# A change to a kernel

A Trainium2 kernel in Tile. Each change is traced through the code before it is run; then its result is given, and at the end why.

## The inputs

From the reference program:

~~~python
D_MODEL = 4096
BATCH = 1
SEQ = 256
DEPTH = 1
GRID_W = 64
CTX_LEN = 256
D_MIX = D_MODEL
W_CONV = D_MIX // 4
W_REC = D_MIX // 4
W_ATT = D_MIX - W_CONV - W_REC
CONV_K = 31
REC_HEADS = 8
REC_BLOCK = W_REC // REC_HEADS
REC_CONV_K = 4
REC_C = 8.0
ATT_HEAD_DIM = 128
ATT_HEADS = W_ATT // ATT_HEAD_DIM
WIN_H = 8
WIN_W = 16
SPLIT_SIZES = (W_CONV, W_CONV, W_CONV, W_REC, W_REC, W_ATT, W_ATT, W_ATT, W_ATT)
N_IN = sum(SPLIT_SIZES)
EPS = 1e-6
kernel_name = "hybrid_conv_rglru_natten_prefix_dit"
_first_inputs = setup_inputs
_narrow_inputs = setup_inputs
~~~

The reference program's inputs, by name, type and shape:

~~~text
x: float32 [1, 256, 4096]
c: float32 [1, 4096]
ctx: float32 [1, 256, 4096]
c_ctx: float32 [4096]
w_ada: float32 [1, 4096, 12288]
b_ada: float32 [1, 12288]
norm_g: float32 [1, 4096]
w_in: float32 [1, 4096, 13312]
conv_w: float32 [1, 31, 1024]
conv_b: float32 [1, 1024]
ln_g: float32 [1, 1024]
ln_b: float32 [1, 1024]
w_pw: float32 [1, 1024, 1024]
b_pw: float32 [1, 1024]
rconv_w: float32 [1, 2, 4, 1024]
rconv_b: float32 [1, 2, 1024]
w_r: float32 [1, 2, 8, 128, 128]
b_r: float32 [1, 2, 1024]
w_i: float32 [1, 2, 8, 128, 128]
b_i: float32 [1, 2, 1024]
lam: float32 [1, 2, 1024]
rpb: float32 [1, 16, 15, 31]
w_out: float32 [1, 4096, 4096]
final_g: float32 [4096]
~~~

## The kernel

This version passes the check below.

~~~python
from contextlib import ExitStack
import numpy as np
import concourse.bass as bass
import concourse.tile as tile
from concourse import mybir
from concourse.masks import make_identity
from concourse._compat import with_exitstack
F32 = mybir.dt.float32
F32R = mybir.dt.float32r
AF = mybir.ActivationFunctionType
ALU = mybir.AluOpType
AX = mybir.AxisListType
PSUM = bass.MemoryType.PSUM
P = 128
D = 4096
KT = D // P
T = 256
EPS = 1e-6
SCALE = P ** -0.5
C_VAL, C_GLU, C_AG, C_RX, C_RG, C_Q, C_K, C_V, C_CG = (
    0, 1024, 2048, 3072, 4096, 5120, 7168, 9216, 11264)
BLOCKS = [1, 2, 3, 3, 3, 4, 4, 4, 4, 4]
PAIRED = 8
NPG, NRAW, NHI = 75, 3, 3
HELD = 12
HP = 200000
ADA_A, ADA_B, CAP = 2.15, 1.2, 4.0
G1, G2, G3 = 0.4, 0.3, 0.4
REC1 = (1, 2, 4, 6, 8)
ORDER = "c0 c1 a0 a1 a2 n a3".split()
@with_exitstack
def tile_hybrid_layer(ctx: ExitStack, tc: tile.TileContext, x, c, cctx_tok, c_ctx, w_ada, b_ada,
                      norm_g, w_in, conv_w, conv_b, ln_g, ln_b, w_pw, b_pw, rconv_w, rconv_b,
                      w_r, b_r, w_i, b_i, lam, rpb, w_out, final_g, masks, out):
    nc = tc.nc
    cp = ctx.enter_context(tc.tile_pool(name="cp", bufs=1))
    wp = ctx.enter_context(tc.tile_pool(name="wp", bufs=2))
    sp = ctx.enter_context(tc.tile_pool(name="sp", bufs=6))
    pg = ctx.enter_context(tc.tile_pool(name="pg", bufs=NPG))
    pp = ctx.enter_context(tc.tile_pool(name="pp", bufs=1, space=PSUM))
    uid = [0]
    off = [0]
    hp = lambda: tc.high_priority(offset=off[0])
    bg = {"q": [], "rate": lambda w: 0.0, "credit": 0.0}
    def background(weight):
        bg["credit"] = min(bg["credit"] + bg["rate"](weight), CAP)
        while bg["q"] and bg["credit"] >= 2.0:
            bg["credit"] -= 2.0
            bg["q"].pop(0)()
    def page(shape, dt=F32, name="pg"):
        uid[0] += 1
        return pg.tile(shape, dt, name=f"{name}_{uid[0]}", tag="pg", bufs=NPG)
    def bank(tag, name):
        uid[0] += 1
        return pp.tile([P, 512], F32, name=f"{name}_{uid[0]}", tag=tag, bufs=5 if tag == "g" else 3)
    def small(n, name):
        uid[0] += 1
        return sp.tile([P, n], F32, name=f"{name}_{uid[0]}", tag="small", bufs=8)
    wada = w_ada[0].rearrange("(k p) n -> p k n", p=P)
    win = w_in[0].rearrange("(k p) n -> p k n", p=P)
    wout = w_out[0].rearrange("(k p) n -> p k n", p=P)
    wpw = w_pw[0].rearrange("(k p) n -> p k n", p=P)
    V, A, S, G = nc.vector, nc.scalar, nc.sync, nc.gpsimd
    ident = cp.tile([P, P], F32, name="ident")
    make_identity(nc, ident)
    cols = cp.tile([P, 5, P], F32, name="cols")
    where = {}
    q128 = lambda v: v.rearrange("(r q) -> r q", q=P)
    cw_rows = conv_w[0].rearrange("k (t q) -> (k t) q", q=P)
    groups = [
        [("c", q128(c[0])), ("c_ctx", q128(c_ctx)), ("norm_g", q128(norm_g[0]))],
        [("b_ada", q128(b_ada[0])), ("ln_g", q128(ln_g[0])), ("b_pw", q128(b_pw[0])),
         ("rcb", rconv_b[0].rearrange("d (t q) -> (d t) q", q=P))],
        [("cw0", cw_rows[0:128])],
        [("cw1", cw_rows[128:248]), ("conv_b", q128(conv_b[0]))],
        [("ln_b", q128(ln_b[0])), ("rcw", rconv_w[0].rearrange("d j (t q) -> (d j t) q", q=P)),
         ("lam", lam[0].rearrange("d (t q) -> (d t) q", q=P)),
         ("b_i", b_i[0].rearrange("d (t q) -> (d t) q", q=P)),
         ("b_r", b_r[0].rearrange("d (t q) -> (d t) q", q=P))],
    ]
    def load_group(gi):
        t = page([P, P], name="rows")
        r = 0
        for name, ap in groups[gi]:
            n = ap.shape[0]
            A.dma_start(t[r:r + n], ap)
            where[name] = (gi, r)
            r += n
        ps = bank("aux", "psc")
        nc.tensor.transpose(ps[:, :r], t[:r], ident[:r, :r])
        V.tensor_copy(cols[:, gi, :r], ps[:, :r])
    def col(name, i, n=1):
        gi, r = where[name]
        return cols[:, gi, r + i:r + i + n]
    load_group(0)
    load_group(1)
    warm = cp.tile([P, 1], F32, name="warm")
    A.activation(warm, ident[:, 0:1], AF.Exp)
    scol = cp.tile([P, 64], F32, name="scol")
    cc64 = cols[:, 0, 0:64]
    V.tensor_scalar(scol, cc64, -80.0, None, ALU.max)
    A.activation(scol, scol, AF.Exp, scale=-1.0)
    V.tensor_scalar(scol, scol, 1.0, None, ALU.add)
    V.reciprocal(scol, scol)
    V.tensor_mul(scol, scol, cc64)
    cpad = [page([P, 16, 32], name="cpad") for _ in range(2)]
    for i in range(2):
        G.memset(cpad[i], 0.0)
        for s in range(2):
            V.tensor_copy(cpad[i][:, :, s:s + 1],
                          scol[:, 32 * s + 16 * i:32 * s + 16 * i + 16].rearrange("p (k o) -> p k o", o=1))
    sel = cp.tile([P, 2], F32, name="sel")
    for s in range(2):
        V.reduce_sum(sel[:, s:s + 1], ident[:, s:P:32], axis=AX.X)
    mask = cp.tile([P, 2, 64], F32, name="mask")
    A.dma_start(mask, masks)
    ones = cp.tile([P, 1], F32, name="ones")
    G.memset(ones, 1.0)
    tiny = cp.tile([P, 1], F32, name="tiny")
    G.memset(tiny, 1e-30)
    modG = cp.tile([P, KT, 2], F32, name="modG")
    modS = cp.tile([P, KT, 2], F32, name="modS")
    gcol = cp.tile([P, KT], F32, name="gcol")
    adas = [page([P, 512], name="adas") for _ in range(2)]
    junk = page([P, 512], name="junk")
    for t in adas + [junk]:
        G.memset(t, 0.0)
    gacc = [cp.tile([P, 512], F32, name=f"gacc{i}") for i in range(2)]
    def accumulate(k, w, n, which):
        for b in which:
            a, s = gacc[b][:, :n], scol[:, 32 * b + k:32 * b + k + 1]
            if k == 0:
                V.tensor_scalar(a, w, s, None, ALU.mult)
            else:
                V.scalar_tensor_tensor(a, w, s, a, ALU.mult, ALU.add)
    def ada_units(k0, s, parts=(0, 1), on_vector=False):
        def fin_(part, st):
            srcs = gacc
            if st is not None:
                srcs = [adas[part]]
                V.tensor_copy(adas[part][:, :s * P], st["ps"][:, :s * P])
            sums = small(8, "sums").rearrange("p (k o) -> p k o", o=2)
            for b, src in enumerate(srcs):
                pm = bank("aux", "psm")
                for i in range(s):
                    nc.tensor.transpose(pm[:, i * P:(i + 1) * P], src[:, i * P:(i + 1) * P], ident)
                if st is None:
                    V.reduce_sum(sums[:, :s, b:b + 1], pm[:, :s * P].rearrange("p (k n) -> p k n", n=P), axis=AX.X)
                else:
                    V.reduce_sum(sums[:, :s], pm[:, :s * P].rearrange("p (k q o) -> p k o q", q=4, o=32)[:, :, 0:2],
                                 axis=AX.X)
            dst = (modG if part == 0 else modS)[:, k0:k0 + s, :]
            ba = col("b_ada", (KT if part == 0 else 0) + k0, s)[:, :, None].to_broadcast([P, s, 2])
            V.tensor_add(dst, sums[:, :s], ba)
            if part == 0:
                V.scalar_tensor_tensor(dst, dst, 1.0, col("norm_g", k0, s)[:, :, None].to_broadcast([P, s, 2]),
                                       ALU.add, ALU.mult)
        units = []
        for part in parts:
            c0 = (D if part == 0 else 0) + k0 * P
            st = {}
            if on_vector:
                def unit(kg, c0=c0):
                    raw = wp.tile([P, 4, 512], F32, name="raw", tag="raw", bufs=NRAW)
                    S.dma_start(raw[:, :, :s * P], wada[:, kg:kg + 4, c0:c0 + s * P])
                    with hp():
                        for j in range(4):
                            accumulate(kg + j, raw[:, j, :s * P], s * P, (0, 1))
                def fin(part=part):
                    with hp():
                        fin_(part, None)
                units += [lambda kg=kg, u=unit: u(kg) for kg in range(0, KT, 4)] + [fin]
                continue
            W = s * P
            kk = 16 // s // 4 * 4
            def unit(kg, W=W, kk=kk, c0=c0, st=st):
                if "ps" not in st:
                    st["ps"] = bank("aux", "psa")
                raw = wp.tile([P, kk, W], F32, name="raw", tag="raw", bufs=NRAW)
                S.dma_start(raw, wada[:, kg:kg + kk, c0:c0 + W])
                with hp():
                    for j in range(kk):
                        k = kg + j
                        q = k % 4
                        nc.tensor.matmul(st["ps"][32 * q:32 * q + 32, :W], cpad[k // 16][:, k % 16, :], raw[:, j, :],
                                         start=(k < 4), stop=(k >= KT - 4))
            units += [lambda kg=kg, u=unit: u(kg) for kg in range(0, KT, kk)]
            def fin(part=part, st=st):
                with hp():
                    fin_(part, st)
            units.append(fin)
        return units
    gated = set()
    def g_units():
        units = []
        for oc in range(8):
            st = {}
            def unit(kg, oc=oc, st=st):
                raw = wp.tile([P, 4, 512], F32, name="raw", tag="raw", bufs=NRAW)
                S.dma_start(raw, wada[:, kg:kg + 4, 2 * D + 512 * oc:2 * D + 512 * oc + 512])
                st["a"] = gacc[oc % 2]
                with hp():
                    for j in range(4):
                        s = scol[:, kg + j:kg + j + 1]
                        if kg + j == 0:
                            V.tensor_scalar(st["a"], raw[:, j], s, None, ALU.mult)
                        else:
                            V.scalar_tensor_tensor(st["a"], raw[:, j], s, st["a"], ALU.mult, ALU.add)
            def fin(oc=oc, st=st):
                pm = bank("aux", "psg")
                for j in range(4):
                    nc.tensor.matmul(pm[:, j:j + 1], st["a"][:, j * P:(j + 1) * P], ones, start=True, stop=True)
                V.tensor_add(gcol[:, 4 * oc:4 * oc + 4], pm[:, 0:4], col("b_ada", 2 * KT + 4 * oc, 4))
                gated.add(oc)
            units += [lambda kg=kg, u=unit: u(kg) for kg in range(0, KT, 4)]
            units.append(fin)
        return units
    def rsqrt(y, v, t):
        A.activation(y, v, AF.Sqrt)
        V.reciprocal(y, y)
        V.tensor_mul(t, y, y)
        V.tensor_mul(t, t, v)
        V.tensor_scalar(t, t, -0.5, 1.5, ALU.mult, ALU.add)
        V.tensor_mul(y, y, t)
    ss = cp.tile([P, 4, 8], F32, name="ss")
    X = {}
    toks = [cctx_tok[0, 0:P], cctx_tok[0, P:2 * P], x[0, 0:P], x[0, P:2 * P]]
    xp = {}
    def load_x(cc):
        for tt in range(4):
            xp[tt, cc] = page([P, 512], name="xp")
            S.dma_start(xp[tt, cc], toks[tt][:, cc * 512:(cc + 1) * 512])
    for cc in range(8):
        load_x(cc)
    for cc in range(8):
        if cc < 2:
            *us, fin = ada_units(0, BLOCKS[0], parts=(cc,))
            for u in us:
                u()
            if cc == 0:
                fin()
        for tt in range(4):
            A.activation(junk, xp[tt, cc], AF.Square, accum_out=ss[:, tt, cc:cc + 1])
        pst = []
        for j in range(4):
            ps = bank("g", "pst")
            for tt in range(4):
                nc.tensor.transpose(ps[:, tt * P:(tt + 1) * P], xp[tt, cc][:, j * P:(j + 1) * P], ident)
            pst.append(ps)
        for j in range(4):
            X[cc * 4 + j] = xp[j, cc]
            V.tensor_copy(xp[j, cc], pst[j])
    off[0] = HP
    with hp():
        rst = cp.tile([P, 4], F32, name="rst")
        V.reduce_sum(rst, ss, axis=AX.X)
        ms, mt = small(4, "ms"), small(4, "mt")
        V.tensor_scalar(ms, rst, 1.0 / D, EPS, ALU.mult, ALU.add)
        rsqrt(rst, ms, mt)
        psr = bank("aux", "psR")
        for tt in range(4):
            nc.tensor.transpose(psr[:, tt * P:(tt + 1) * P], rst[:, tt:tt + 1].to_broadcast([P, P]), ident)
        R = page([P, 512], name="R")
        V.tensor_copy(R, psr)
    fin()
    CH, LH = {}, {}
    def make_h(k):
        h = page([P, 512], name="h")
        CH[k] = page([P, 2, T], F32R, name="ch")
        LH[k] = page([P, 2, T], F32R, name="lh")
        for s, dst in ((1, CH[k]), (0, LH[k])):
            sl = slice(0, T) if s == 1 else slice(T, 2 * T)
            V.scalar_tensor_tensor(h[:, sl], X[k][:, sl], modG[:, k, s:s + 1], R[:, sl], ALU.mult, ALU.mult)
            A.activation(dst[:, 0], h[:, sl], AF.Identity, bias=modS[:, k, s:s + 1])
            V.scalar_tensor_tensor(dst[:, 1], h[:, sl], modS[:, k, s:s + 1], dst[:, 0].bitcast(F32),
                                   ALU.add, ALU.subtract)
        del X[k]
    def weights(view, ks, c0):
        for i in range(0, len(ks), 4):
            kp = ks[i:i + 4]
            raw = wp.tile([P, 4, 512], F32, name="raw", tag="raw", bufs=NRAW)
            S.dma_start(raw[:, :len(kp)], view[:, kp[0]:kp[0] + len(kp), c0:c0 + 512])
            for o in range(0, len(kp), 2):
                n = min(2, len(kp) - o)
                hi = wp.tile([P, 2, 512], F32R, name="hi", tag="hi", bufs=NHI)
                lo = wp.tile([P, 2, 512], F32R, name="lo", tag="lo", bufs=NHI)
                with hp():
                    A.copy(hi[:, :n], raw[:, o:o + n])
                    V.tensor_sub(lo[:, :n], raw[:, o:o + n], hi[:, :n].bitcast(F32))
                yield kp[o:o + n], hi, lo
    def gemm_cm(view, ks, c0, movs):
        nb = 2 * len(movs)
        banks = [bank("g", "gcm") for _ in range(nb)]
        for kp, wh, wl in weights(view, ks, c0):
            for nt in range(4):
                for j, k in enumerate(kp):
                    last = k == ks[-1]
                    seq = [(wh, m, 0) for m in range(len(movs))] + [(wh, m, 1) for m in range(len(movs))] + \
                          [(wl, m, 0) for m in range(len(movs))]
                    for qi, (w, m, part) in enumerate(seq):
                        r = nt * len(movs) + m
                        first = k == ks[0] and qi < len(movs) and r % 2 == 0
                        nc.tensor.matmul(banks[r // 2][:, (r % 2) * T:(r % 2) * T + T],
                                         w[:, j, nt * P:(nt + 1) * P], movs[m][k][:, part],
                                         start=first, stop=last and qi >= 2 * len(movs), skip_group_check=True)
            background(len(movs))
        return banks
    def gemm_tm(view, ks, c0, stats, end=True):
        banks = [bank("g", "gtm") for _ in stats]
        for kp, wh, wl in weights(view, ks, c0):
            for b, (src, t0) in enumerate(stats):
                for j, k in enumerate(kp):
                    hh, hl = src[k][:, 0, t0:t0 + P], src[k][:, 1, t0:t0 + P]
                    first = k == ks[0]
                    last = end and k == ks[-1]
                    nc.tensor.matmul(banks[b], hh, wh[:, j], start=first, stop=False)
                    nc.tensor.matmul(banks[b], hh, wl[:, j], start=False, stop=False)
                    nc.tensor.matmul(banks[b], hl, wh[:, j], start=False, stop=last)
            background(len(stats) / 2)
        return banks
    hbi = cp.tile([P, 16], F32, name="hbi")
    hbr = cp.tile([P, 16], F32, name="hbr")
    nbr = cp.tile([P, 16], F32, name="nbr")
    p4 = cp.tile([P, 16], F32, name="p4")
    n4 = cp.tile([P, 16], F32, name="n4")
    hlb = cp.tile([P, 8], F32, name="hlb")
    hpw = cp.tile([P, 8], F32, name="hpw")
    def columns():
        V.tensor_scalar(hbi, col("b_i", 0, 16), 0.5, None, ALU.mult)
        V.tensor_scalar(hbr, col("b_r", 0, 16), 0.5, None, ALU.mult)
        V.tensor_scalar(nbr, col("b_r", 0, 16), -1.0, None, ALU.mult)
        V.tensor_scalar(hlb, col("ln_b", 0, 8), 0.5, None, ALU.mult)
        V.tensor_scalar(hpw, col("b_pw", 0, 8), 0.5, None, ALU.mult)
        lm = col("lam", 0, 16)
        sA, sB, sC, sD = (small(16, "sfp") for _ in range(4))
        V.tensor_scalar(sA, lm, -1.0, None, ALU.mult)
        V.tensor_tensor(sA, sA, lm, ALU.min)
        A.activation(sA, sA, AF.Exp)
        V.tensor_scalar(sB, sA, 2.0, None, ALU.add)
        V.reciprocal(sB, sB)
        V.tensor_mul(sB, sA, sB)
        V.tensor_mul(sC, sB, sB)
        V.tensor_scalar(sD, sC, 1.0 / 19, 1.0 / 17, ALU.mult, ALU.add)
        for n in (15, 13, 11, 9, 7, 5, 3, 1):
            V.tensor_mul(sD, sD, sC)
            V.tensor_scalar(sD, sD, 1.0 / n, None, ALU.add)
        V.tensor_mul(sD, sD, sB)
        V.tensor_scalar(sD, sD, 2.0, None, ALU.mult)
        V.tensor_scalar(sA, lm, -1.0, 0.0, ALU.mult, ALU.max)
        V.tensor_add(sD, sD, sA)
        V.tensor_scalar(p4, sD, 4.0, None, ALU.mult)
        V.tensor_scalar(n4, sD, -4.0, None, ALU.mult)
    rec = []
    def ybs(n):
        return acc[("r", n // 4), n % 4 // 2 * 2][:, (n % 2) * T:(n % 2) * T + T]
    def recurrence(n):
        if not rec:
            rec.extend([page([P, 512], name="rec") for _ in range(3)] for _ in range(2))
            rec.extend(page([P, 2, 2, P], name="gw") for _ in range(2))
        Xr = acc[("r", n // 4), n % 4]
        x3 = Xr.rearrange("p (s t) -> p s t", s=2)
        gw = rec[2 + n % 2]
        for d in range(2):
            G.dma_start(gw[:, d, 0], w_r[0, d, n])
            G.dma_start(gw[:, d, 1], w_i[0, d, n])
        cis = (n, 8 + n)
        for d in range(2):
            xc = rec[d][0]
            tap = lambda j: col("rcw", (d * 4 + j) * 8 + n)
            xc3 = xc.rearrange("p (s t) -> p s t", s=2)
            V.tensor_scalar(xc, Xr, tap(3 if d == 0 else 0), col("rcb", cis[d]), ALU.mult, ALU.add)
            for s in (1, 2, 3):
                if d == 0:
                    o, i_, w = xc3[:, :, s:], x3[:, :, :T - s], tap(3 - s)
                else:
                    o, i_, w = xc3[:, :, :T - s], x3[:, :, s:], tap(s)
                V.scalar_tensor_tensor(o, i_, w, o, ALU.mult, ALU.add)
        prs = []
        for d in range(2):
            xc, e, ti = rec[d]
            ci = cis[d]
            pr = bank("aux", "pr")
            nc.tensor.matmul(pr, gw[:, d, 0], xc, start=True, stop=True)
            pi = bank("aux", "pi")
            nc.tensor.matmul(pi, gw[:, d, 1], xc, start=True, stop=True)
            A.activation(ti, pi, AF.Tanh, bias=hbi[:, ci:ci + 1], scale=0.5)
            A.activation(e, pr, AF.Relu, bias=nbr[:, ci:ci + 1], scale=-1.0)
            A.activation(pr, pr, AF.Tanh, bias=hbr[:, ci:ci + 1], scale=0.5)
            prs.append(pr)
        for d in range(2):
            xc, e, ti = rec[d]
            A.activation(e, e, AF.Exp, scale=-1.0)
            A.activation(prs[d], prs[d], AF.Abs)
            V.scalar_tensor_tensor(ti, ti, 1.0, xc, ALU.add, ALU.mult)
            V.scalar_tensor_tensor(e, prs[d], 1.0, e, ALU.add, ALU.mult)
        for d in range(2):
            xc, e, ti = rec[d]
            ci = cis[d]
            A.activation(xc, e, AF.Exp, scale=n4[:, ci:ci + 1])
            A.activation(e, e, AF.Tanh, scale=p4[:, ci:ci + 1])
            A.activation(prs[d], xc, AF.Square)
        for d in range(2):
            e = rec[d][1]
            V.scalar_tensor_tensor(e, prs[d], 1.0, e, ALU.add, ALU.mult)
        for d in range(2):
            e = rec[d][1]
            A.activation(e, e, AF.Sqrt, bias=tiny)
        for d in range(2):
            a, e, ti = rec[d]
            V.scalar_tensor_tensor(ti, e, 0.5, ti, ALU.mult, ALU.mult)
            if d == 0:
                V.tensor_tensor_scan(e, a, ti, 0.0, ALU.mult, ALU.add)
            else:
                for s, init in ((0, 0.0), (1, e[:, 0:1])):
                    sl = slice(s * T, s * T + T)
                    V.tensor_tensor_scan(e[:, sl][:, ::-1], a[:, sl][:, ::-1], ti[:, sl][:, ::-1], init,
                                         ALU.mult, ALU.add)
        V.tensor_add(ybs(n), rec[0][1][:, T:], rec[1][1][:, T:])
    acc = {}
    side = [lambda n=n: recurrence(n) for n in range(8)]
    def aside(n=1):
        for _ in range(n):
            if side:
                side.pop(0)()
    def spill(banks, key):
        for i, b in enumerate(banks):
            with hp():
                if (key, i) not in acc:
                    acc[key, i] = page([P, 512], name="acc")
                    A.copy(acc[key, i], b)
                else:
                    V.tensor_add(acc[key, i], acc[key, i], b)
    starts = [sum(BLOCKS[:i]) for i in range(len(BLOCKS))]
    done = set()
    aq = []
    bi = 1
    while bi < len(BLOCKS):
        if bi < PAIRED:
            aq += ada_units(starts[bi], BLOCKS[bi])
        else:
            pe = ada_units(starts[bi], BLOCKS[bi]) + [lambda bi=bi: done.add(bi)]
            bi += 1
            pe += ada_units(starts[bi], BLOCKS[bi], parts=(0,))
            ve = ada_units(starts[bi], BLOCKS[bi], parts=(1,), on_vector=True)
            for i, u in enumerate(pe):
                aq.append(u)
                n = len(ve) * (i + 1) // len(pe) - len(ve) * i // len(pe)
                aq += ve[len(ve) * i // len(pe):][:n]
        aq.append(lambda bi=bi: done.add(bi))
        bi += 1
    gq = g_units()
    bg["q"] = aq + gq
    bg["rate"] = lambda w: ADA_A * w - ADA_B if len(done) + 1 < len(BLOCKS) else G1 * w
    with hp():
        for k in range(BLOCKS[0]):
            make_h(k)
    chunks = [("r", 0), ("k", 0), ("v", 0), ("k", 1), ("v", 1), ("k", 2), ("v", 2), ("k", 3), ("r", 1), ("v", 3)]
    for bi, s in enumerate(BLOCKS):
        k0 = starts[bi]
        ks = list(range(k0, k0 + s))
        more = bi + 1 < len(BLOCKS)
        if not more:
            chunks = sorted(chunks, key=lambda u: u[0] != "r")
        for ci, (kind, i) in enumerate(chunks):
            if kind == "r":
                bk = gemm_cm(win, ks, C_RX + 512 * i, [CH, LH])
            elif kind == "k":
                bk = gemm_cm(win, ks, C_K + 512 * i, [CH])
            else:
                bk = gemm_tm(win, ks, C_V + 512 * i, [(CH, 0), (CH, P), (LH, 0), (LH, P)])
            spill(bk, (kind, i))
            if ci == 8 and more:
                while bi + 1 not in done:
                    bg["q"].pop(0)()
                with hp():
                    for k in range(k0 + s, k0 + s + BLOCKS[bi + 1]):
                        make_h(k)
            if bi == 1 and ci < 3:
                load_group(2 + ci)
            if bi == 2 and ci == 0:
                columns()
            if not more and ci in REC1:
                aside()
    def cw(tap, t):
        r = tap * 8 + t
        return col("cw0", r) if r < 128 else col("cw1", r - 128)
    ALLK = list(range(KT))
    MIX = {}
    def split_mix(k, src):
        MIX[k] = page([P, 2, T], F32R, name="mix")
        A.copy(MIX[k][:, 0], src)
        V.tensor_sub(MIX[k][:, 1], src, MIX[k][:, 0].bitcast(F32))
    def silu2(b):
        t = page([P, 512], name="sil")
        with hp():
            A.activation(t, b, AF.Tanh, scale=0.5)
            V.scalar_tensor_tensor(t, t, 1.0, b, ALU.add, ALU.mult)
        return t
    atts = []
    def attention(h, q, kl, cg):
        i = h % 4
        kc = acc[("k", h // 4), i // 2][:, (i % 2) * T:(i % 2) * T + T]
        if h in (0, 4):
            atts.append([page([P, 6, 64], name="B"), page([P, 512], name="pr"), page([P, 512], name="pr")])
        B3, *Ps = atts[h % len(atts)]
        for rl in range(2):
            G.dma_start(B3[64 * rl:64 * rl + 64],
                        bass.AP(tensor=rpb.tensor, offset=rpb.offset + h * 465 + (5 - rl) * 31 - 48,
                                ap=[[1, 64], [31, 6], [1, 64]]))
        G.tensor_mul(B3, B3, mask[:, 0:1].to_broadcast([P, 6, 64]))
        G.tensor_add(B3, B3, mask[:, 1:2].to_broadcast([P, 6, 64]))
        B = B3.rearrange("p a b -> p (a b)")
        for qt in range(2):
            ps = bank("aux", "sc")
            qq = q[:, qt * P:(qt + 1) * P]
            nc.tensor.matmul(ps[:, :T], qq, kc, start=True, stop=True)
            nc.tensor.matmul(ps[:, T:], qq, kl, start=True, stop=True)
            off = P * (1 - qt)
            V.tensor_add(ps[:, T:], ps[:, T:], B[:, off:off + T])
            nm, sm = small(1, "nm"), small(1, "sm")
            V.reduce_max(nm, ps, axis=AX.X, negate=True)
            A.activation(Ps[qt], ps, AF.Exp, bias=nm, accum_out=sm)
            V.reciprocal(sm, sm)
            V.tensor_scalar(Ps[qt], Ps[qt], sm, None, ALU.mult)
        pt = []
        for kp in range(2):
            ps = bank("aux", "pt")
            for kt in range(2):
                for qt in range(2):
                    nc.tensor.transpose(ps[:, kt * T + qt * P:kt * T + qt * P + P],
                                        Ps[qt][:, (2 * kp + kt) * P:(2 * kp + kt + 1) * P], ident)
            pt.append(ps)
        for kp in range(2):
            A.copy(Ps[kp], pt[kp])
        ps = bank("aux", "y")
        for kt in range(4):
            nc.tensor.matmul(ps[:, :T], acc[("v", h // 4), kt][:, i * P:(i + 1) * P],
                             Ps[kt // 2][:, (kt % 2) * T:(kt % 2) * T + T], start=(kt == 0), stop=(kt == 3))
        cg4 = cg.rearrange("p (r c) -> p r c", c=64)
        V.scalar_tensor_tensor(cg4, cg4, 0.5, ps[:, :T].rearrange("p (r c) -> p r c", c=64)[:, :, ::-1],
                               ALU.mult, ALU.mult)
        split_mix(16 + h, cg)
    def att_group(g):
        kl, q, cg = [], [], []
        for b in gemm_cm(win, ALLK, C_K + 512 * g, [LH]):
            t = page([P, 2, T], name="kl")
            with hp():
                A.copy(t.rearrange("p a b -> p (a b)"), b)
            kl += [t[:, 0], t[:, 1]]
        aside()
        for b in gemm_cm(win, ALLK, C_Q + 512 * g, [LH]):
            t = page([P, 2, T], name="q")
            with hp():
                A.mul(t.rearrange("p a (r c) -> p (a r) c", c=64)[:, :, ::-1],
                      b.rearrange("p (r c) -> p r c", c=64), SCALE)
            q += [t[:, 0], t[:, 1]]
        aside()
        for b in gemm_cm(win, ALLK, C_CG + 512 * g, [LH]):
            t = silu2(b).rearrange("p (a b) -> p a b", a=2)
            cg += [t[:, 0], t[:, 1]]
        aside()
        for i in range(4):
            attention(4 * g + i, q[i], kl[i], cg[i])
    upad, cv = {}, {}
    def conv_in(g):
        vals = []
        for b in gemm_cm(win, ALLK, C_VAL + 512 * g, [LH]):
            t = page([P, 512], name="val")
            with hp():
                A.mul(t, b, 0.5)
            vals.append(t)
        aside()
        for bi, b in enumerate(gemm_cm(win, ALLK, C_GLU + 512 * g, [LH])):
            t = page([P, 512], name="glu")
            with hp():
                A.activation(t, b, AF.Tanh, scale=0.5)
            for j in range(2):
                n = 4 * g + 2 * bi + j
                upad[n] = page([P, T + 30], name="upad")
                G.memset(upad[n][:, 0:15], 0.0)
                G.memset(upad[n][:, T + 15:T + 30], 0.0)
                V.scalar_tensor_tensor(upad[n][:, 15:T + 15], t[:, j * T:j * T + T], 1.0,
                                       vals[bi][:, j * T:j * T + T], ALU.add, ALU.mult)
        aside()
    def conv(n):
        if n % 2 == 0:
            cv[n // 2] = page([P, 2, T], name="cv")
        o = cv[n // 2][:, n % 2]
        V.tensor_scalar(o, upad[n][:, 0:T], cw(0, n), col("conv_b", n), ALU.mult, ALU.add)
        for tap in range(1, 31):
            V.scalar_tensor_tensor(o, upad[n][:, tap:tap + T], cw(tap, n), o, ALU.mult, ALU.add)
    SH = {}
    def conv_ln():
        om = page([P, P], name="om")
        G.memset(om, 1.0 / 1024)
        pm = bank("aux", "mu")
        for n in range(8):
            nc.tensor.matmul(pm[:, :T], om, cv[n // 2][:, n % 2], start=(n == 0), stop=(n == 7))
        t1, t2 = page([P, 2, T], name="lnt"), page([P, 2, T], name="lnt")
        mu, rs, var, tv = t1[:, 0], t1[:, 1], t2[:, 0], t2[:, 1]
        A.copy(mu, pm[:, :T])
        for m in range(4):
            V.tensor_sub(cv[m], cv[m], mu[:, None, :].to_broadcast([P, 2, T]))
        pv = bank("aux", "var")
        sq = page([P, 2, T], name="sq")
        for n in range(8):
            A.activation(sq[:, n % 2], cv[n // 2][:, n % 2], AF.Square)
            nc.tensor.matmul(pv[:, :T], om, sq[:, n % 2], start=(n == 0), stop=(n == 7))
        V.tensor_scalar(var, pv[:, :T], EPS, None, ALU.add)
        rsqrt(rs, var, tv)
        for n in range(8):
            o = cv[n // 2][:, n % 2]
            th = sq[:, n % 2]
            V.scalar_tensor_tensor(o, o, col("ln_g", n), rs, ALU.mult, ALU.mult)
            A.activation(th, o, AF.Tanh, bias=hlb[:, n:n + 1], scale=0.5)
            V.tensor_scalar(o, o, col("ln_b", n), None, ALU.add)
            V.scalar_tensor_tensor(o, th, 1.0, o, ALU.add, ALU.mult)
            SH[n] = page([P, 2, T], F32R, name="sh")
            A.copy(SH[n][:, 0], o)
            V.tensor_sub(SH[n][:, 1], o, SH[n][:, 0].bitcast(F32))
    bg["rate"] = lambda w: G2 * w
    for step in ORDER:
        if step[0] == "a":
            att_group(int(step[1]))
        elif step[0] == "c":
            conv_in(int(step[1]))
            side += [lambda n=n: conv(n) for n in range(4 * int(step[1]), 4 * int(step[1]) + 4)]
        elif step[0] == "n":
            aside(16)
            conv_ln()
        else:
            aside(int(step[1]))
    for g in range(2):
        for bi, b in enumerate(gemm_cm(win, ALLK, C_RG + 512 * g, [LH])):
            t = silu2(b)
            for j in range(2):
                n = 4 * g + 2 * bi + j
                yb = ybs(n)
                V.scalar_tensor_tensor(yb, t[:, j * T:j * T + T], 0.5, yb, ALU.mult, ALU.mult)
                split_mix(8 + n, yb)
    PW = []
    for g in range(2):
        for bi, b in enumerate(gemm_cm(wpw, list(range(8)), 512 * g, [SH])):
            t = page([P, 512], name="pw")
            for j in range(2):
                n = 4 * g + 2 * bi + j
                with hp():
                    V.tensor_scalar(t[:, j * T:j * T + T], b[:, j * T:j * T + T], 0.25, hpw[:, n:n + 1],
                                    ALU.mult, ALU.add)
            PW.append(t)
    for g in range(2):
        for bi, b in enumerate(gemm_cm(win, ALLK, C_AG + 512 * g, [LH])):
            t = silu2(b)
            pw = PW[2 * g + bi]
            V.tensor_mul(pw, pw, t)
            for j in range(2):
                split_mix(4 * g + 2 * bi + j, pw[:, j * T:j * T + T])
    korder = list(range(16, 32)) + list(range(8, 16)) + list(range(8))
    bg["rate"] = lambda w: G3 * w
    s2 = cp.tile([P, 2, 8], F32, name="s2")
    Y = {}
    for oc in range(8):
        c0 = oc * 512
        xr = []
        for tt in range(2):
            t = page([P, 512], name="xr")
            G.dma_start(t, x[0, tt * P:(tt + 1) * P, c0:c0 + 512])
            xr.append(t)
        fg = page([P, 512], name="fg")
        G.dma_start(fg, final_g[c0:c0 + 512][None, :].to_broadcast([P, 512]))
        gl = page([P, 512], name="gl")
        def gate():
            while oc not in gated:
                bg["q"].pop(0)()
            pgl = bank("aux", "pgl")
            for j in range(4):
                nc.tensor.transpose(pgl[:, j * P:(j + 1) * P],
                                    gcol[:, 4 * oc + j:4 * oc + j + 1].to_broadcast([P, P]), ident)
            A.copy(gl, pgl)
        def row(tt, b):
            y = Y[tt, oc] = page([P, 512], name="y")
            with hp():
                V.tensor_mul(y, b, gl)
                V.tensor_add(y, y, xr[tt])
                A.activation(xr[tt], y, AF.Square, accum_out=s2[:, tt, oc:oc + 1])
            V.tensor_mul(y, y, fg)
        if oc < 7:
            bk = gemm_tm(wout, korder, c0, [(MIX, 0), (MIX, P)])
            gate()
            for tt in range(2):
                row(tt, bk[tt])
            continue
        gate()
        bk = gemm_tm(wout, korder[:-HELD], c0, [(MIX, 0), (MIX, P)], end=False)
        held = []
        for i in range(KT - HELD, KT, 2):
            kp = korder[i:i + 2]
            raw = wp.tile([P, 4, 512], F32, name="raw", tag="raw", bufs=NRAW)
            S.dma_start(raw[:, 0:2], wout[:, kp[0]:kp[0] + 2, c0:c0 + 512])
            for j, k in enumerate(kp):
                hi, lo = page([P, 512], F32R, name="hh"), page([P, 512], F32R, name="hl")
                with hp():
                    A.copy(hi, raw[:, j])
                    V.tensor_sub(lo, raw[:, j], hi.bitcast(F32))
                held.append((k, hi, lo))
        for tt in range(2):
            for k, hi, lo in held:
                m = MIX[k][:, :, tt * P:(tt + 1) * P]
                nc.tensor.matmul(bk[tt], m[:, 0], hi, start=False, stop=False)
                nc.tensor.matmul(bk[tt], m[:, 0], lo, start=False, stop=False)
                nc.tensor.matmul(bk[tt], m[:, 1], hi, start=False, stop=k == korder[-1])
            row(tt, bk[tt])
            with hp():
                rf, ms, mt = small(1, "rf"), small(1, "ms"), small(1, "mt")
                V.reduce_sum(rf, s2[:, tt], axis=AX.X)
                V.tensor_scalar(ms, rf, 1.0 / D, EPS, ALU.mult, ALU.add)
                rsqrt(rf, ms, mt)
            for o in range(8):
                y = Y[tt, o]
                if o % 3 == 2:
                    A.mul(y, y, rf)
                else:
                    V.tensor_scalar(y, y, rf, None, ALU.mult)
                S.dma_start(out[0, tt * P:(tt + 1) * P, o * 512:(o + 1) * 512], y)
_INS = ["x", "c", "ctx", "c_ctx", "w_ada", "b_ada", "norm_g", "w_in", "conv_w", "conv_b", "ln_g", "ln_b",
        "w_pw", "b_pw", "rconv_w", "rconv_b", "w_r", "b_r", "w_i", "b_i", "lam", "rpb", "w_out", "final_g"]
def _window():
    qc = 63 - np.arange(P) % 64
    start = np.clip(qc - 8, 0, 48)
    kc = np.arange(64)
    inside = (kc[None, :] >= start[:, None]) & (kc[None, :] < start[:, None] + 16)
    return np.stack([inside, np.where(inside, 0.0, -1e30)], axis=1).astype(np.float32)
def kernel(**inputs):
    import concourse.bacc as _bacc
    from concourse.bass_utils import run_bass_kernel_spmd as _run
    nc = _bacc.Bacc("TRN2", target_bir_lowering=False, num_devices=1)
    arrays, args = {}, []
    def add(name, a):
        a = np.ascontiguousarray(a)
        arrays[name] = a
        args.append(nc.dram_tensor(name, a.shape, mybir.dt.from_np(a.dtype), kind="ExternalInput").ap())
    order = ["x", "c", "ctx", "c_ctx"] + _INS[4:]
    for name in order:
        add(f"in_{name}_dram", inputs[name])
    add("in_masks_dram", _window())
    args.append(nc.dram_tensor("out_0_dram", (1, T, D), F32, kind="ExternalOutput").ap())
    with tile.TileContext(nc, schedule_with_timeline_sim=True) as tc:
        tile_hybrid_layer(tc, *args)
    r = _run(nc, [arrays], core_ids=[0])
    return r.results[0]["out_0_dram"]
~~~

## The check

Each version is built for the chip and then run in the instruction-level simulator with its race detector on. The run must end, and the outputs must be finite and agree with the reference within bounds. A version can fail by a data race, a semaphore race, a deadlock, NaN or inf, wrong values, a read of memory that it has not written, or a refusal by the build. The simulator fills memory that was never written with NaN and refuses most reads of bytes that still belong to an earlier tile. Tile gives a tile its slot at its first write; tiles of one tag take their slots in the order in which the code first writes them, while other ready work may be reordered; a deadlock over slots is found when the kernel is built. The race detector takes semaphore waits and drains, with what follows from them, as order. Queue order serves between TensorE's matmuls and transposes, except in the row-tile case below; on another engine it does not order a compute instruction's write after an earlier compute instruction's read, whatever the distance. It also counts as data races, when nothing orders them, two engines on one PSUM bank and 32-partition quadrant, reads included; two matmuls from different row tiles of one tiling mode into one bank and quadrant; and two Pool instructions in which different Q7 cores both read or both write the same 16 partitions, the cores being counted from each operand's start partition. A wait on an engine's compute instruction covers its earlier compute instructions. Most reads of SBUF or PSUM bytes last written under another tensor's name are refused, padding included.

## Change 1, to the kernel above

~~~diff
--- before.py
+++ after.py
@@ -21,7 +21,7 @@
     0, 1024, 2048, 3072, 4096, 5120, 7168, 9216, 11264)
 BLOCKS = [1, 2, 3, 3, 3, 4, 4, 4, 4, 4]
 PAIRED = 8
-NPG, NRAW, NHI = 75, 3, 3
+NPG, NRAW, NHI, NH4 = 69, 3, 3, 6
 HELD = 12
 HP = 200000
 ADA_A, ADA_B, CAP = 2.15, 1.2, 4.0
@@ -50,6 +50,9 @@
     def page(shape, dt=F32, name="pg"):
         uid[0] += 1
         return pg.tile(shape, dt, name=f"{name}_{uid[0]}", tag="pg", bufs=NPG)
+    def wide(shape, dt=F32, name="wide"):
+        uid[0] += 1
+        return pg.tile(shape, dt, name=f"{name}_{uid[0]}", tag="wide", bufs=NH4)
     def bank(tag, name):
         uid[0] += 1
         return pp.tile([P, 512], F32, name=f"{name}_{uid[0]}", tag=tag, bufs=5 if tag == "g" else 3)
@@ -263,18 +266,21 @@
         R = page([P, 512], name="R")
         V.tensor_copy(R, psr)
     fin()
-    CH, LH = {}, {}
+    H4, CH, LH = {}, {}, {}
     def make_h(k):
-        h = page([P, 512], name="h")
-        CH[k] = page([P, 2, T], F32R, name="ch")
+        h = X[k]
+        H4[k] = wide([P, 2, 2, T], F32R, name="h4")
+        CH[k] = H4[k][:, :, 0]
+        for s in (1, 0):
+            sl = slice(0, T) if s == 1 else slice(T, 2 * T)
+            hi, lo = H4[k][:, 0, 1 - s], H4[k][:, 1, 1 - s]
+            V.scalar_tensor_tensor(h[:, sl], h[:, sl], modG[:, k, s:s + 1], R[:, sl], ALU.mult, ALU.mult)
+            A.activation(hi, h[:, sl], AF.Identity, bias=modS[:, k, s:s + 1])
+            V.scalar_tensor_tensor(lo, h[:, sl], modS[:, k, s:s + 1], hi.bitcast(F32), ALU.add, ALU.subtract)
+        del X[k]
+    def keep_h(k):
         LH[k] = page([P, 2, T], F32R, name="lh")
-        for s, dst in ((1, CH[k]), (0, LH[k])):
-            sl = slice(0, T) if s == 1 else slice(T, 2 * T)
-            V.scalar_tensor_tensor(h[:, sl], X[k][:, sl], modG[:, k, s:s + 1], R[:, sl], ALU.mult, ALU.mult)
-            A.activation(dst[:, 0], h[:, sl], AF.Identity, bias=modS[:, k, s:s + 1])
-            V.scalar_tensor_tensor(dst[:, 1], h[:, sl], modS[:, k, s:s + 1], dst[:, 0].bitcast(F32),
-                                   ALU.add, ALU.subtract)
-        del X[k]
+        A.copy(LH[k], H4[k][:, :, 1].bitcast(F32))
     def weights(view, ks, c0):
         for i in range(0, len(ks), 4):
             kp = ks[i:i + 4]
@@ -304,6 +310,17 @@
                                          w[:, j, nt * P:(nt + 1) * P], movs[m][k][:, part],
                                          start=first, stop=last and qi >= 2 * len(movs), skip_group_check=True)
             background(len(movs))
+        return banks
+    def gemm_both(view, ks, c0):
+        banks = [bank("g", "gcb") for _ in range(4)]
+        for kp, wh, wl in weights(view, ks, c0):
+            for nt in range(4):
+                for j, k in enumerate(kp):
+                    sl = slice(nt * P, (nt + 1) * P)
+                    nc.tensor.matmul(banks[nt], wh[:, j, sl], H4[k][:, 0], start=k == ks[0], stop=False)
+                    nc.tensor.matmul(banks[nt], wh[:, j, sl], H4[k][:, 1], start=False, stop=False)
+                    nc.tensor.matmul(banks[nt], wl[:, j, sl], H4[k][:, 0], start=False, stop=k == ks[-1])
+            background(2)
         return banks
     def gemm_tm(view, ks, c0, stats, end=True):
         banks = [bank("g", "gtm") for _ in stats]
@@ -355,8 +372,10 @@
         return acc[("r", n // 4), n % 4 // 2 * 2][:, (n % 2) * T:(n % 2) * T + T]
     def recurrence(n):
         if not rec:
-            rec.extend([page([P, 512], name="rec") for _ in range(3)] for _ in range(2))
-            rec.extend(page([P, 2, 2, P], name="gw") for _ in range(2))
+            t = [wide([P, 2, 512], name="rec") for _ in range(3)]
+            rec.extend([t[d][:, 0], t[d][:, 1], t[2][:, d]] for d in range(2))
+            gws = wide([P, 2, 2, 2, P], name="gw")
+            rec.extend(gws[:, i] for i in range(2))
         Xr = acc[("r", n // 4), n % 4]
         x3 = Xr.rearrange("p (s t) -> p s t", s=2)
         gw = rec[2 + n % 2]
@@ -462,12 +481,10 @@
         if not more:
             chunks = sorted(chunks, key=lambda u: u[0] != "r")
         for ci, (kind, i) in enumerate(chunks):
-            if kind == "r":
-                bk = gemm_cm(win, ks, C_RX + 512 * i, [CH, LH])
-            elif kind == "k":
-                bk = gemm_cm(win, ks, C_K + 512 * i, [CH])
+            if kind == "v":
+                bk = gemm_tm(win, ks, C_V + 512 * i, [(CH, 0), (CH, P)])
             else:
-                bk = gemm_tm(win, ks, C_V + 512 * i, [(CH, 0), (CH, P), (LH, 0), (LH, P)])
+                bk = gemm_both(win, ks, (C_RX if kind == "r" else C_K) + 512 * i)
             spill(bk, (kind, i))
             if ci == 8 and more:
                 while bi + 1 not in done:
@@ -475,6 +492,9 @@
                 with hp():
                     for k in range(k0 + s, k0 + s + BLOCKS[bi + 1]):
                         make_h(k)
+            if ci == 4:
+                for k in ks:
+                    keep_h(k)
             if bi == 1 and ci < 3:
                 load_group(2 + ci)
             if bi == 2 and ci == 0:
@@ -497,11 +517,11 @@
             V.scalar_tensor_tensor(t, t, 1.0, b, ALU.add, ALU.mult)
         return t
     atts = []
-    def attention(h, q, kl, cg):
+    def attention(h, q, vl, cg):
         i = h % 4
-        kc = acc[("k", h // 4), i // 2][:, (i % 2) * T:(i % 2) * T + T]
         if h in (0, 4):
-            atts.append([page([P, 6, 64], name="B"), page([P, 512], name="pr"), page([P, 512], name="pr")])
+            prs = wide([P, 2, 512], name="pr")
+            atts.append([page([P, 6, 64], name="B"), prs[:, 0], prs[:, 1]])
         B3, *Ps = atts[h % len(atts)]
         for rl in range(2):
             G.dma_start(B3[64 * rl:64 * rl + 64],
@@ -513,8 +533,7 @@
         for qt in range(2):
             ps = bank("aux", "sc")
             qq = q[:, qt * P:(qt + 1) * P]
-            nc.tensor.matmul(ps[:, :T], qq, kc, start=True, stop=True)
-            nc.tensor.matmul(ps[:, T:], qq, kl, start=True, stop=True)
+            nc.tensor.matmul(ps, qq, acc[("k", h // 4), i], start=True, stop=True)
             off = P * (1 - qt)
             V.tensor_add(ps[:, T:], ps[:, T:], B[:, off:off + T])
             nm, sm = small(1, "nm"), small(1, "sm")
@@ -534,19 +553,20 @@
             A.copy(Ps[kp], pt[kp])
         ps = bank("aux", "y")
         for kt in range(4):
-            nc.tensor.matmul(ps[:, :T], acc[("v", h // 4), kt][:, i * P:(i + 1) * P],
+            v = acc[("v", h // 4), kt] if kt < 2 else vl[kt - 2]
+            nc.tensor.matmul(ps[:, :T], v[:, i * P:(i + 1) * P],
                              Ps[kt // 2][:, (kt % 2) * T:(kt % 2) * T + T], start=(kt == 0), stop=(kt == 3))
         cg4 = cg.rearrange("p (r c) -> p r c", c=64)
         V.scalar_tensor_tensor(cg4, cg4, 0.5, ps[:, :T].rearrange("p (r c) -> p r c", c=64)[:, :, ::-1],
                                ALU.mult, ALU.mult)
         split_mix(16 + h, cg)
     def att_group(g):
-        kl, q, cg = [], [], []
-        for b in gemm_cm(win, ALLK, C_K + 512 * g, [LH]):
-            t = page([P, 2, T], name="kl")
+        vl, q, cg = [], [], []
+        for b in gemm_tm(win, ALLK, C_V + 512 * g, [(LH, 0), (LH, P)]):
+            t = page([P, 512], name="vl")
             with hp():
-                A.copy(t.rearrange("p a b -> p (a b)"), b)
-            kl += [t[:, 0], t[:, 1]]
+                A.copy(t, b)
+            vl.append(t)
         aside()
         for b in gemm_cm(win, ALLK, C_Q + 512 * g, [LH]):
             t = page([P, 2, T], name="q")
@@ -560,8 +580,8 @@
             cg += [t[:, 0], t[:, 1]]
         aside()
         for i in range(4):
-            attention(4 * g + i, q[i], kl[i], cg[i])
-    upad, cv = {}, {}
+            attention(4 * g + i, q[i], vl, cg[i])
+    upad, ups, cv = {}, [], {}
     def conv_in(g):
         vals = []
         for b in gemm_cm(win, ALLK, C_VAL + 512 * g, [LH]):
@@ -576,7 +596,9 @@
                 A.activation(t, b, AF.Tanh, scale=0.5)
             for j in range(2):
                 n = 4 * g + 2 * bi + j
-                upad[n] = page([P, T + 30], name="upad")
+                if n % 3 == 0:
+                    ups.append(wide([P, 3, T + 30], name="upad"))
+                upad[n] = ups[n // 3][:, n % 3]
                 G.memset(upad[n][:, 0:15], 0.0)
                 G.memset(upad[n][:, T + 15:T + 30], 0.0)
                 V.scalar_tensor_tensor(upad[n][:, 15:T + 15], t[:, j * T:j * T + T], 1.0,
@@ -733,7 +755,7 @@
 def kernel(**inputs):
     import concourse.bacc as _bacc
     from concourse.bass_utils import run_bass_kernel_spmd as _run
-    nc = _bacc.Bacc("TRN2", target_bir_lowering=False, num_devices=1)
+    nc = _bacc.Bacc("TRN2", target_bir_lowering=False, num_devices=1, dynamic_dma_scratch_size=4096)
     arrays, args = {}, []
     def add(name, a):
         a = np.ascontiguousarray(a)
~~~

### Trace

1. The hunks, in order.
   - Constants: tag `pg` goes from 75 to 69 slots, and `NH4 = 6` is new.
   - `wide()`: a new tag `wide` in the same pool.
   - `make_h`: works in place on `X[k]` and writes `H4[k]` [P,2,2,T]; `CH[k]` becomes a view. `keep_h` copies the latent half to `LH[k]`.
   - `gemm_both`: four `g` banks with 512-column moving operands.
   - `recurrence`: scratch and gate weights become four `wide` tiles.
   - Chunk loop: `v` covers the context only, `k` covers both halves, and `keep_h` runs at `ci == 4`.
   - `attention` and `att_group`: latent V replaces latent K; the two score matmuls become one; the `pr` pair is one `wide` tile.
   - `conv_in`: three `upad` per `wide` tile.
   - `kernel`: DMA scratch of 4096.

2. Space. The largest `wide` tile is 4096 bytes (`H4`, `rec` and `gws` alike; `upad` is 3·286·4 = 3432). Old: 75·2048 = 153600, plus 16384 scratch, is 169984. New: 69·2048 = 141312, plus 6·4096 = 24576, plus 4096, is 169984. The total is identical in bytes, so it fits if it fitted before. The largest Pool DMA here is the `rpb` one with 64·6 = 384 runs. Software descriptors are 16 bytes, spread over 16 partitions per ring, so 4096 bytes per partition hold far more.

3. Layout of `H4`. For s=1, `1 - s` is 0 and `sl` is 0:T, the context. For s=0 the index is 1, the latent. `H4[k][:, 0]` is therefore hi as [context | latent], 512 contiguous columns, and `[:, 1]` is lo. `CH[k][:, part]` selects the context with part as dim 1, as `gemm_tm` indexes it. `keep_h` reads `H4[k][:, :, 1]`, hi and lo of the latent, already rounded, and writes an F32R tile. Values are preserved.

4. `gemm_both`. Bank `nt` gets start at `k == ks[0]`, one matmul over the whole bank, then hi·lo and lo·hi without start. One output fills exactly one 2 KiB bank, the limit the Trainium skill's "PSUM — Partial Sum Buffer" gives. Old `gemm_cm` placed r = 2nt+m at the same bank and column, so `acc["r"]` keeps its layout. The [P,2,256] moving operand against a [P,512] output has equal element counts in equal order. No printed line makes the ranks disagree harmfully; a small builder risk remains.

5. Attention. `acc[("k", g), i]` is head i as [context | latent], so a single product gives the old `ps[:, :T]` and `ps[:, T:]`. V for kt 0,1 is the context `acc`; kt 2,3 is `vl[0]`, `vl[1]` from LH tokens 0 and P. The key order matches the scores.

6. `wide` slots in the blocks. Can 4 + 4 `H4` tiles deadlock in 6 slots? The next block's third and fourth `H4` wait for the current block's release, whose last reader is chunk 9. Chunk 9 follows in code but needs only raw, hi, lo and `g` slots, plus two acc pages in block 0, where only 3 `H4` exist. It is ready work and proceeds.

7. Last block: `H4` holds 4 and recurrence(0) at ci 1 wants 4 more. First writes run `gws`, t0, t1, t2; two get slots and t1 waits for chunk 9. Can this block chunk 9? The stuck recurrence holds back later `aux` tiles, so a `psg` of `g_units` may stall, and then a `gacc` WAR could pin raw slots. Ada needs 11+6·19+19+19 = 163 units, finishing about the start of block 8. Block 8 then adds roughly 6 g units, r0 and r1 about 2, and the rest of block 9 about 5. About 13 to 15 units reach oc 1, in `gacc[1]`; a return to `gacc[0]` would need unit 19. Raw keeps moving, chunk 9 ends, `H4` is released. It closes.

8. `wide` later. rec 4 + `upad` 2 = 6 after c0. The tile for n=6 comes after recurrence(7), called in conv_in(1)'s first `aside`, the last user of the four. Then 3 + `pr` 2 = 5.

9. `pg` slots early. In block 0: X 31 after make_h(0), cpad 2, adas 2, R 1, acc up to 30 at ci 8, LH 1: 67. Block 1 after `keep_h`: 29+3+5+32 = 69, exactly full. `load_group` pages come before `keep_h`, at 67+1. Later blocks keep X+LH at 32 or less, so 69 again is the ceiling.

10. `pg` in a0. LH 32, r 4 (the odd ones are freed by recurrences 1, 3, 5, 7), k 16, v 8, cv 2, vl 2, q 2, cg 2, B 1 = 69. The first MIX comes after the head's score matmuls, which free `acc[("k",0),0]`.

11. `pg` in a1. 32+4+12+6+cv 4+B 1+MIX 4+6 = 69. Is the second B the 70th? `atts[h % len(atts)]` at h=4 is `atts[0]`, so it is first written at h=5. MIX[20] took the k page of head 4, so it must wait. Head 5's two score matmuls need no B and take two of three `aux` banks; after them k(1,1) and q page 0 are free. B and MIX[21] get those.

12. `conv_ln` before a3: 60 + om, lnt 2, sq = 64; SH 8 against cv releases peaks at 69. Then a3: 32+4+4+2+B 2+MIX 12+SH 8 = 64, plus vl 2, q 2, cg 2 = 70. The second cg page waits. Head 12 needs only the first cg page, and its score matmuls free k(3,0), which the second cg takes. MIX[28] then waits for head 13's scores, whose `aux` banks depend on no MIX; they free k(3,1) and q page 0. It closes, tightly.

13. The tail. RG peaks near 66, PW at 66, AG about 64. In oc 7, 32+14+4 = 50 plus 24 held would be 74, but the first gemm's 20 MIX keys have their last readers there and are released before the held tiles need them.

14. Shared tiles and races. `upad` thirds, `rec` halves and `gws` halves are disjoint ranges under one tile name, written before being read; the third part of the last `upad` tile is never read. In-place `h` is ordered by tracked dependencies. The Pool memsets all start at partition 0, so cores keep their own partitions.

15. Weighing. Layout and numerics agree, and the space total is byte-equal. The riskiest new access is the slot demand of 70 in a3, closed by `nc.tensor.matmul(ps, qq, acc[("k", h // 4), i], ...)`, which frees a page without waiting for cg or MIX; next is the last block's recurrence over 6 `wide` slots. The forecast is a pass, with a slot deadlock as the main residual risk.

Verdict before the run: it passes the check (chance of passing: 81 in 100).

### Result

The version passed the check. It also gave the right result on a Trainium2 chip.

## Why change 1 passed

A near version deadlocked:

~~~text
DeadlockException: Deadlock detected!
Tile upad_625_9052 (needed by I-9053, InstMemset from kernel.py::600) is waiting for a slot of tag 'pg' of pool 'pg' (bufs=69); all of that tag's slots are held by acc_100_622, acc_101_624, acc_104_640, acc_105_642, acc_112_684, acc_113_686, acc_114_688, acc_115_690, acc_118_706, acc_119_708, acc_126_755, acc_127_757, acc_128_759, acc_129_761, acc_132_777, acc_133_779, acc_138_823, acc_139_825, acc_140_827, acc_141_829, acc_148_860, acc_150_864, acc_157_903, acc_158_905, acc_90_568, acc_92_572, acc_98_618, acc_99_620, glu_623_9046, lh_120_710, lh_181_1115, lh_182_1117, lh_231_1712, lh_232_1714 [cut]
[cut]
~~~

From that version to this one:

~~~diff
--- before.py
+++ after.py
@@ -582,5 +582,5 @@
         for i in range(4):
             attention(4 * g + i, q[i], vl, cg[i])
-    upad, cv = {}, {}
+    upad, ups, cv = {}, [], {}
     def conv_in(g):
         vals = []
@@ -597,5 +597,7 @@
             for j in range(2):
                 n = 4 * g + 2 * bi + j
-                upad[n] = page([P, T + 30], name="upad")
+                if n % 3 == 0:
+                    ups.append(wide([P, 3, T + 30], name="upad"))
+                upad[n] = ups[n // 3][:, n % 3]
                 G.memset(upad[n][:, 0:15], 0.0)
                 G.memset(upad[n][:, T + 15:T + 30], 0.0)
~~~

The rule, from the message and the check, is that tag `pg` has 69 slots and a first write must find one. The near version stops at the second `glu` bank of `conv_in(1)`.

By then recurrences 0 to 7 are traced and the odd `r` pages are free. `acc` holds 4 + 16 + 8 = 28 pages, which is exactly the number of `acc` names in the message. With 32 `LH` pages that makes 60.

In the near version each `upad[n]` was also a `pg` page. Seven of them, `vals[1]` and `glu_623` bring the tag to 69, and `upad[7]` is the seventieth. `glu_623` and `vals[1]` are freed only after the write into `upad[7]`, while that tile's first write, a `G.memset`, waits for a slot. This matches `upad_625`, two uids after `glu_623`; the list is cut, so `n` = 7 comes from the count.

`ups.append(wide([P, 3, T + 30], name="upad"))` moves the eight pages into three `wide` tiles, leaving `pg` near 63 there. `wide` holds four recurrence tiles and two `upad` tiles, which is six. The third, for `n` = 6, comes after the first `aside()` of `conv_in(1)` has traced `recurrence(7)`, the last user of those four.

The trace in hindsight. The forecast was right. Step 8 decided it: it counts 4 + 2 = 6 `wide` slots and places the tile for `n` = 6 after `recurrence(7)`. One number in step 12 is too high: `om` and the second `lnt` page have their last readers before the first `SH` write, so `conv_ln` peaks at 67 pages there, not 69. The error is on the safe side.

The other recounts of steps 9 to 12 hold: 69, 69, 69, then 64 + 6 = 70 in a3. The trace never counts `pg` during c0 and c1, where the near version stopped, and so does not say what moving `upad` protects.

Step 7 rests on estimated unit rates; recounted, 163 ada units and about 13 gate units agree. The pass settles the builder doubt in step 4, the smaller DMA scratch in step 2, and the waits argued in steps 6, 7, 11 and 12.

To carry over. When a change cuts a shared tag's slots and moves tiles to another tag, count both tags at each phase where the moved tiles pile up, including inputs that are freed only after the waiting tile is written.
